# A change to a kernel

A Trainium2 kernel in raw Bass. Each change is traced through the code before it is run; then its result is given, and at the end why.

## The inputs

From the reference program:

~~~python
D_MODEL = 1024
BATCH = 1
SEQ = 512
DEPTH = 2
CHUNK = 64
EPS = 1e-6
N_EVEN = (DEPTH + 1) // 2
N_ODD = DEPTH // 2
A_WIDTH = 512
A_BLOCKS = 8
A_BLOCK = A_WIDTH // A_BLOCKS
CONV_WIDTH = 4
RG_C = 8.0
B_HEADS = 8
B_HEAD_DIM = 64
B_WIDTH = B_HEADS * B_HEAD_DIM
LEFT_CHUNKS = 8
BAND = LEFT_CHUNKS + 1
REL_CLIP = 256
AB_IN = 2 * A_WIDTH + 3 * B_WIDTH
AB_MIX = A_WIDTH + B_WIDTH
C_HEADS = 8
C_DK = 128
C_DV = 128
C_WIDTH = C_HEADS * C_DK
C_IN = 2 * C_HEADS * C_DK + 2 * C_HEADS * C_DV
N_GROUPS = 4
EXPERTS_PER_GROUP = 8
N_EXPERTS = N_GROUPS * EXPERTS_PER_GROUP
TOP_K = 2
D_EXPERT = 512
MOE_BLOCK = 128
kernel_name = "hybrid_rglru_chunkattn_hgrn2_hmoe"
_drawn_inputs = setup_inputs
def setup_inputs(seed: int = 0) -> dict:
    key = jax.random.key(seed)
    ks = jax.random.split(key, 24)
    def nrm(k, shape, scale):
        return jax.random.normal(k, shape, jnp.float32) * scale
    u = jax.random.uniform(ks[11], (N_EVEN, A_WIDTH), jnp.float32, minval=0.9, maxval=0.999)
    log_a = jnp.log(u) / RG_C
    rg_lambda = log_a - jnp.log(-jnp.expm1(log_a))
    return {
        "x": nrm(ks[0], (BATCH, SEQ, D_MODEL), 1.0),
        "norm_mix_g": 1.0 + nrm(ks[1], (DEPTH, D_MODEL), 0.02),
        "norm_ffn_g": 1.0 + nrm(ks[2], (DEPTH, D_MODEL), 0.02),
        "norm_final_g": 1.0 + nrm(ks[3], (D_MODEL,), 0.02),
        "ab_w_in": nrm(ks[4], (N_EVEN, D_MODEL, AB_IN), D_MODEL ** -0.5),
        "ab_conv_w": nrm(ks[5], (N_EVEN, CONV_WIDTH, A_WIDTH), CONV_WIDTH ** -0.5),
        "ab_conv_b": nrm(ks[6], (N_EVEN, A_WIDTH), 0.01),
        "rg_w_a": nrm(ks[7], (N_EVEN, A_BLOCKS, A_BLOCK, A_BLOCK), A_BLOCK ** -0.5),
        "rg_b_a": nrm(ks[8], (N_EVEN, A_WIDTH), 0.01),
        "rg_w_x": nrm(ks[9], (N_EVEN, A_BLOCKS, A_BLOCK, A_BLOCK), A_BLOCK ** -0.5),
        "rg_b_x": nrm(ks[10], (N_EVEN, A_WIDTH), 0.01),
        "rg_lambda": rg_lambda,
        "attn_rel_bias": nrm(ks[12], (N_EVEN, B_HEADS, 2 * REL_CLIP + 1), 0.1),
        "ab_w_out": nrm(ks[13], (N_EVEN, AB_MIX, D_MODEL), AB_MIX ** -0.5),
        "c_w_in": nrm(ks[14], (N_ODD, D_MODEL, C_IN), D_MODEL ** -0.5),
        "c_lb_logits": nrm(ks[15], (N_ODD + 1, C_WIDTH), 0.5),
        "c_norm_g": 1.0 + nrm(ks[16], (N_ODD, C_HEADS * C_DV), 0.02),
        "c_w_out": nrm(ks[17], (N_ODD, C_HEADS * C_DV, D_MODEL), (C_HEADS * C_DV) ** -0.5),
        "moe_router_group": nrm(ks[18], (DEPTH, D_MODEL, N_GROUPS), D_MODEL ** -0.5),
        "moe_router_expert": nrm(ks[19], (DEPTH, D_MODEL, N_EXPERTS), D_MODEL ** -0.5),
        "moe_w_gate": nrm(ks[20], (DEPTH, N_EXPERTS, D_MODEL, D_EXPERT), D_MODEL ** -0.5),
        "moe_w_up": nrm(ks[21], (DEPTH, N_EXPERTS, D_MODEL, D_EXPERT), D_MODEL ** -0.5),
        "moe_w_down": nrm(ks[22], (DEPTH, N_EXPERTS, D_EXPERT, D_MODEL), D_EXPERT ** -0.5),
    }
def setup_inputs(seed=0):
    import zlib
    import numpy as np
    out = dict(_drawn_inputs(seed))
    spreads = {}
    factors = {'norm_final_g': 8.991, 'rg_b_a': 22.563, 'rg_b_x': 5.039, 'c_norm_g': 3.296}
    for name, (base, spread) in spreads.items():
        noise = np.random.default_rng([zlib.crc32(name.encode()), seed]).standard_normal(out[name].shape)
        drawn = base * np.exp(spread * noise) if base else spread * noise
        out[name] = __import__('jax').numpy.asarray(drawn.astype(out[name].dtype))
    for name, factor in factors.items():
        out[name] = (out[name] * factor).astype(out[name].dtype)
    return out
~~~

## The kernel

This version passes the check below. Parts that the changes do not touch are left out, as marked.

~~~python
from contextlib import ExitStack
import math
import numpy as np
import concourse.bass as bass
from concourse import mybir
ALU = mybir.AluOpType
ACT = mybir.ActivationFunctionType
AX = mybir.AxisListType
F32 = mybir.dt.float32
U32 = mybir.dt.uint32
I32 = mybir.dt.int32
P = 128
D = 1024
T = 512
NT = T // P
NC = D // P
# ... lines 17 to 21 left out
HEADS_C = 8
LEVELS = 7
NG, NPG = 4, 8
NE = NG * NPG
# ... lines 26 to 38 left out
SLOTS, SLOT = 9, 8 * 512
# ... lines 40 to 54 left out
    def add(self, job, bank):
        self.jobs[job] = (bank, self.uses[bank])
        self.uses[bank] += 1
# ... lines 58 to 64 left out
def trunk(nc, x, cols, final_g, ab_w_in, rg_w_a, rg_w_x, bias_rev, ab_w_out, c_w_in, c_w_out, router,
          w_gate, w_up, w_down, out):
    with ExitStack() as ctx:
# ... lines 68 to 91 left out
        ring = sb("ring", [P, SLOTS, SLOT])
# ... lines 93 to 131 left out
        def slots(first, count):
            return ring[:, first:first + count, :].rearrange("p a b -> p (a b)")
# ... lines 134 to 138 left out
        xT = low.rearrange("p (c t) -> p c t", c=NC)
        xh = ring[:, 8, :].rearrange("p (t d) -> p t d", t=NT)
        xs = ring[:, 5, :].rearrange("p (t d) -> p t d", t=NT)
        def w_raw(u):
            return ring[:, W_SLOT[u], 0:2048].rearrange("p (c n) -> p c n", c=NC)
        def w_new(u, i):
            return ring[:, W_SLOT[u], 2048 + 512 * i:2560 + 512 * i].rearrange("p (c n) -> p c n", c=KH)
# ... lines 146 to 149 left out
        def kept_sums(u):
            return ring[:, W_SLOT[u], 3584:4096].rearrange("p (b t) -> p b t", b=2)
# ... lines 152 to 161 left out
        x_form = {"1": m0["x1"], "6": m0["x6"], "7": m0["x7"], "11": xT[:, 0:KH, 0:H2], "22": xT[:, KH:NC, H2:T],
                  "3": xT[:, 0:KH, H2:T], "4": xT[:, KH:NC, 0:H2]}
# ... lines 164 to 178 left out
        fin_c = ring[:, 0, D:2 * D]
        hg = ring[:, 3, :].rearrange("p (t d) -> p t d", t=NT)
        more_slots = EXPERT_SLOTS[(NS + 1) % 3]
        xh2 = ring[:, 6, :].rearrange("p (t d) -> p t d", t=NT)
# ... lines 183 to 193 left out
        def yrow(t):
            return ring[:, (2, 8)[t // 2], (t % 2) * 2 * D:(t % 2 + 1) * 2 * D].rearrange("p (k d) -> p k d", k=2)
        filled = [sem(f"filled{b}") for b in range(8)]
        drained = [sem(f"drained{b}") for b in range(8)]
        ring_in = [sem(f"ring_in{s}") for s in range(SLOTS)]
# ... lines 199 to 233 left out
        silu_ready, half_out = sem("silu_ready"), sem("half_out")
# ... lines 235 to 239 left out
        bk = Banks(8)
# ... lines 241 to 245 left out
        def plan_norm(n):
            for t in range(NT):
                for half in range(2):
                    bk.add(("xt", n, t, half), 2 * t + half if n == 0 else moe_bank(0, ADD_BANKS[t][half]))
        def plan_moe(l):
            for nb in range(2):
                for t in range(NT):
                    bk.add(("out", l, t, nb), moe_bank(l, 4 * nb + t))
            for t in range(NT):
                for half in range(2):
                    bk.add(("xt", 2 * l + 1, t, half),
                           moe_bank(l, 2 * (t % 2) + half if t < NT - 1 else 6 - half))
                bk.add(("lg", l, t), moe_bank(l, 4 + t % 2))
                bk.add(("pos", l, t), moe_bank(l, 4 + t % 2))
            bk.add(("gu", l, 1), moe_bank(l, 6))
            bk.add(("tab", l), moe_bank(l, 6))
            for g in range(NE // PICK):
                for b in range(PB):
                    bk.add(("pick", l, g, b), moe_bank(l, b))
            for e in range(NE):
                if e != 1:
                    bk.add(("gu", l, e), moe_bank(l, 3 if e >= NS and e % 2 else 7))
                bk.add(("ht", l, e), moe_bank(l, 4))
                bk.add(("dn", l, e), moe_bank(l, {NS + 1: 2, NS + 3: 7}.get(e, 5)))
            bk.add(("gt", l), moe_bank(l, 6))
            for t in range(NT):
                for nb in range(2):
                    bk.add(("add", l, t, nb), moe_bank(l, ADD_BANKS[t][nb]))
        plan_norm(0)
        for m in range(4):
            bk.add(("v", m), 4 + m)
        for u in range(UNITS):
            for k, job in enumerate(("X", "Y", "Z")):
                bk.add((job, u), 3 * (u % 2) + k)
            bk.add(("Y2", u), 3 * (u % 2) + 1)
        for m in range(4):
            bk.add(("even", m), 6)
            bk.add(("odd", m), 7)
        for n in range(NA + 2):
            for z in range(2):
                if n < NA:
                    bk.add(("S", n, z), z)
                if 1 <= n <= NA:
                    bk.add(("T", n - 1, z), 2 + z)
            if n >= 2:
                bk.add(("O", n - 2), 4 + n % 2)
        plan_moe(0)
        plan_norm(2)
# ... lines 294 to 300 stand in the diff
                    bk.add(("osum", H - 2), 6)
                if 1 <= H <= HEADS_C:
                    for L in (2 * k, 2 * k + 1):
                        bk.add(("lev", H - 1, L), 4 + L % 2)
                    if k == 1:
                        bk.add(("khT", H - 1), 6)
                    if k == 2:
                        bk.add(("dst", H - 1), 6)
        plan_moe(1)
        def wait_full(eng, job):
            b, n = bk.jobs[job]
            eng.wait_ge(filled[b], n + 1)
        def wait_drained(eng, job):
            b, n = bk.jobs[job]
            eng.wait_ge(drained[b], n + 1)
        def drains(ins, job):
            ins.then_inc(drained[bk.jobs[job][0]], 1)
        def bank(job):
            return ps[bk.jobs[job][0]]
        loads = [0] * SLOTS
        w0_in, w1_in, e_in = [], [], []
# ... lines 322 to 328 left out
        for l in range(2):
            if l == 1:
                for i in range(HEADS_C + 2):
                    place(w1_in, (0, 2, 1)[i % 3])
# ... lines 333 to 340 left out
        def wblock(s, n):
            return ring[:, s, :].rearrange("p (c n) -> p c n", c=n)
        block = ctx.enter_context(nc.Block())
        @block.sync
        def _(sp):
            for t in range(NT):
                sp.dma_start(xs[:, t, :], x[0, t * P:(t + 1) * P, :]).then_inc(x_in[t], 16)
            def unit_load(u):
                sp.dma_start(w_raw(u), ab_w_in[0][:, u * 256:(u + 1) * 256].rearrange("(c p) n -> p c n", p=P)
                             ).then_inc(ring_in[W_SLOT[u]], 16)
            def out_load(nb):
                s, _ = w0_in[UNITS + nb]
                sp.dma_start(wblock(s, NC), ab_w_out[0][:, nb * 512:(nb + 1) * 512].rearrange("(c p) n -> p c n", p=P)
                             ).then_inc(ring_in[s], 16)
# ... lines 355 to 405 left out
            def weight_load(l, e, part):
                w, (s, _) = (w_gate, w_up, w_down)[part], e_in[l * NE + e][part]
                sp.dma_start(ring[:, s, :], by_partition(w[l, e:e + 1])).then_inc(ring_in[s], 16)
            def half_load(l, e, part, half):
                w, (s, _), n = (w_gate, w_up, w_down)[part], e_in[l * NE + e][part], SLOT // 2
                sp.dma_start(ring[:, s, half * n:(half + 1) * n],
                             by_partition(w[l, e:e + 1])[:, half * n:(half + 1) * n]
                             ).then_inc(half_in[e, part] if half == 0 and (e, part) in HALVES else ring_in[s], 16)
            def moe_loads(l):
# ... lines 415 to 422 left out
                else:
                    wait_full(sp, ("c", HEADS_C - 1, 3))
                    weight_load(l, 2, 0)
                    sp.wait_ge(y_ready, HEADS_C)
# ... lines 427 to 434 left out
                def piece(e, lo, hi):
                    for part in range(2):
                        w, (s, _) = (w_gate, w_up)[part], e_in[l * NE + e][part]
                        sp.dma_start(ring[:, s, lo * 512:hi * 512], by_partition(w[l, e:e + 1])[:, lo * 512:hi * 512]
                                     ).then_inc(ring_in[s], 16)
# ... lines 440 to 449 left out
                for e in (3, 4):
                    wait_full(sp, ("dn", l, e - 3))
# ... lines 452 to 456 left out
                wait_full(sp, ("dn", l, 2))
                weight_load(l, 5, 2)
                for e in range(6, NS):
# ... lines 460 to 462 left out
                    wait_full(sp, ("dn", l, e - 3))
# ... lines 464 to 468 left out
                for e in (NS, NS + 1):
                    wait_full(sp, ("dn", l, e - 3))
# ... lines 471 to 476 left out
                wait_full(sp, ("dn", l, NS - 1))
                weight_load(l, NS + 2, 2)
                wait_full(sp, ("dn", l, NS))
                half_load(l, NS + 3, 2, 0)
                half_load(l, NS + 3, 2, 1)
            def more_loads(l):
# ... lines 483 to 485 left out
                with sp.If(more > 0):
                    with sp.Fori(0, NE) as e:
                        srcs = [by_partition(w[l, bass.ds(e, 1)]) for w in (w_gate, w_up, w_down)]
                        sp.wait_ge(o["pe"], e * (4 * (BLOCKS - 1)) + 1)
                        for s, src in zip(more_slots, srcs):
                            sp.dma_start(ring[:, s, :], src).then_inc(o["w"], 16)
                    sp.wait_ge(o["pe"], NE * 4 * (BLOCKS - 1) + 1)
            def rows_back(l):
                sp.wait_ge(ov_done, l + 1)
                back = y_d[l].rearrange("(k t p) d -> t p k d", k=2, t=NT)
                for t in range(NT):
                    wait_full(sp, ("gu" if t < 2 else "dn", l, NS + 1))
# ... lines 498 to 501 left out
            for i, (s, _) in enumerate(w1_in):
                if i == 1:
                    sp.wait_ge(h_ready, 4)
                if i == 2:
                    wait_full(sp, ("dn", 0, NE - 1))
                if i >= 3:
                    wait_full(sp, ("c", i - 3, 3))
                if i < HEADS_C:
                    sp.dma_start(ring[:, s, :], c_w_in[i]).then_inc(ring_in[s], 16)
                else:
                    nb = i - HEADS_C
                    sp.dma_start(wblock(s, NC), c_w_out[0][:, nb * 512:(nb + 1) * 512]
                                 .rearrange("(c p) n -> p c n", p=P)).then_inc(ring_in[s], 16)
# ... lines 515 to 529 left out
        def _(pe):
            def opens(job):
                b, n = bk.jobs[job]
                if n > 0:
                    pe.wait_ge(drained[b], n)
                return ps[b]
            def fills(ins, job):
                ins.then_inc(filled[bk.jobs[job][0]], 1)
            def turn_rows(n, tiles=range(NT)):
                for t in tiles:
                    pe.wait_ge(xh_ready, n // 2 * NT + t + 1)
                    src = xh if n == 0 else xh2
                    for half in range(2):
                        job = ("xt", n, t, half)
                        dst = opens(job)
                        for c in range(4):
                            mm = nc.tensor.transpose(dst[:, c * P:(c + 1) * P],
                                                     src[:, t, (half * 4 + c) * P:(half * 4 + c + 1) * P], ident[:])
                        fills(mm, job)
            def xT_ready(n, tiles=range(NT)):
                for t in tiles:
                    for half in range(2):
                        wait_drained(pe, ("xt", n, t, half))
            def out_part(l, block, y, t, nb, c):
                s, k = block
                job = ("out", l, t, nb)
                if c == 0:
                    pe.wait_ge(ring_in[s], 16 * k)
                    opens(job)
                mm = nc.tensor.matmul(bank(job)[:], y[:, c, t * P:(t + 1) * P], wblock(s, NC)[:, c, :],
                                      start=(c == 0), stop=(c == NC - 1))
                if c == NC - 1:
                    fills(mm, job)
            def out_proj(l, blocks, y, begun):
# ... lines 564 to 566 left out
                        out_part(l, blocks[0], y, t, 0, c)
                for t in range(NT):
                    for c in range(begun[1][t], NC):
                        out_part(l, blocks[1], y, t, 1, c)
                        if t > 0 and c == 1:
                            turn_raw(l, t - 1)
                        if t > 0 and c == 3:
                            logits(l, t - 1)
                    if t > 0:
                        positions(l, t - 1)
                pick_first(l, 0, range(0, 4))
                turn_raw(l, NT - 1)
# ... lines 579 to 586 stand in the diff
                for z in range(2):
                    mm = nc.tensor.matmul(dst[64 * z:64 * z + 64], a[:, 64 * z:64 * z + 64], b, start=start, stop=stop)
                return mm
            def turn_raw(l, t):
                n = 2 * l + 1
                for nb in range(2):
                    wait_drained(pe, ("out", l, t, nb))
                for half in range(2):
                    job = ("xt", n, t, half)
                    dst = opens(job)
                    for c in range(4):
                        mm = nc.tensor.transpose(dst[:, c * P:(c + 1) * P], h_cols(t, half * 4 + c), ident[:])
                    fills(mm, job)
            def logits(l, t):
# ... lines 601 to 604 left out
                dst = opens(("lg", l, t))
                for c in range(NC):
                    mm = halves(dst[:, 0:NG + NE], hx["hT"][:, c, :], rt[:, l, c, :], c == 0, c == NC - 1)
                fills(mm, ("lg", l, t))
            def positions(l, t):
                pe.wait_ge(one_hot, l * NT + t + 1)
                dst = opens(("pos", l, t))
# ... lines 612 to 614 left out
                fills(mm, ("pos", l, t))
            def pick_first(l, t, cs=range(NC)):
                pe.wait_ge(sel_ready, (l * (NE // PICK + 3)) + t + 1)
                n = PICK * CAP
                for c in cs:
                    job = ("pick", l, 0, c // CB)
                    if t == 0 and c % CB == 0:
                        opens(job)
                    mm = halves(bank(job)[:, (c % CB) * n:(c % CB + 1) * n], h_cols(t, c), hx["sel"][:, t, :],
                                t == 0 and c % CB == 0, t == NT - 1 and c % CB == CB - 1)
                    if t == NT - 1 and c % CB == CB - 1:
                        fills(mm, job)
            def pick(l, g, b, steps):
                job, n = ("pick", l, g, b), PICK * CAP
                if steps[0] == 0:
                    pe.wait_ge(sel_ready, (l * (NE // PICK + 3)) + 3 + g + 1)
                    opens(job)
                for i in steps:
                    c, t = i // NT, i % NT
                    mm = halves(bank(job)[:, c * n:(c + 1) * n], h_cols(t, CB * b + c), me["sel"][:, t, 0:n],
                                i == 0, i == CB * NT - 1)
                if steps[-1] == CB * NT - 1:
                    fills(mm, job)
            def project_values():
                for i in range(4):
                    pe.wait_ge(v_in[i], 16)
                    for m in range(4):
                        job = ("v", m)
                        if i == 0:
                            opens(job)
                        if i % 2 == 0:
                            wait_drained(pe, ("xt", 0, m, i // 2))
                        for c in (2 * i, 2 * i + 1):
                            mm = nc.tensor.matmul(bank(job)[:], xT[:, c, m * P:(m + 1) * P], wblock(V_SLOT, NC)[:, c, :],
                                                  start=(c == 0), stop=(c == NC - 1))
                        if i == 3:
                            fills(mm, job)
# ... lines 652 to 656 left out
            def unit_main(u, first=True, rest=True):
                if first:
                    s, k = w0_in[u]
                    pe.wait_ge(ring_in[s], 16 * k)
                    X = opens(("X", u))
# ... lines 662 to 664 left out
                    fills(product(X[:, H2:T], u, "2", "11", False, True), ("X", u))
                if rest:
                    if u == 0:
                        pe.wait_ge(x_formed, 5)
                    Y = opens(("Y", u))
                    product(Y[:, 0:H2], u, "11", "3", True, False)
                    fills(product(Y[:, H2:T], u, "22", "4", False, True), ("Y", u))
                    Z = opens(("Z", u))
                    pe.wait_ge(forms_ready, 5 * u + 5)
                    fills(product(Z[:, 0:H2], u, "1", "1", True, True), ("Z", u))
            def unit_late(u):
                Y = opens(("Y2", u))
                product(Y[:, 0:H2], u, "6", "6", False, False, True)
                fills(product(Y[:, H2:T], u, "7", "7", False, True, True), ("Y2", u))
            def gates(m):
# ... lines 680 to 682 left out
                even, odd = opens(("even", m)), opens(("odd", m))
                low_rows, high_rows = slice(0, 64), slice(64, P)
                for w, cols_even, cols_odd in ((m0["wa"], low_rows, high_rows), (m0["wx"], high_rows, low_rows)):
                    for dst, rows, part in ((even, low_rows, cols_even), (odd, high_rows, cols_odd)):
                        mm = nc.tensor.matmul(dst[part], w[rows, m, rows], m0["xc"][rows, m, :], start=True, stop=True)
                        if w is m0["wx"]:
                            fills(mm, ("even" if rows is low_rows else "odd", m))
            def scores(n):
# ... lines 691 to 696 left out
                for a, b in zip(cuts, cuts[1:]):
                    for z in range(2):
                        part = slice(64 * z, 64 * z + 64)
                        if a == 0:
                            opens(("S", n, z))
                        mm = nc.tensor.matmul(bank(("S", n, z))[:, a:b], m0["q"][part, pair, i * P:(i + 1) * P],
                                              m0["k"][part, pair, a:b], start=True, stop=True)
                        if b == N:
                            fills(mm, ("S", n, z))
            def turn_probs(n):
                i = n % NT
                pe.wait_ge(prob_ready, n + 1)
                for z in range(2):
                    dst = opens(("T", n, z))
# ... lines 711 to 713 left out
                    fills(mm, ("T", n, z))
            def values(n):
# ... lines 716 to 721 left out
                dst = opens(("O", n))
# ... lines 723 to 728 left out
                fills(mm, ("O", n))
            pe.wait_ge(made, 1)
            turn_rows(0)
# ... lines 732 to 793 left out
            def slot_table(l):
                pe.wait_ge(slots_hot, l + 1)
                dst = opens(("tab", l))
# ... lines 797 to 800 left out
                fills(mm, ("tab", l))
            def first_gate_up(l):
                for e in range(2):
                    for s, k in e_in[l * NE + e][0:2]:
                        pe.wait_ge(ring_in[s], 16 * k)
                    opens(("gu", l, e))
# ... lines 807 to 812 left out
                    fills(mm, ("gu", l, e))
            def turn(l, e):
                wait_drained(pe, ("gu", l, e))
                opens(("ht", l, e))
                pe.sem_inc(turning, 1)
                fills(turn_hidden(l), ("ht", l, e))
            def out_rows(l, e):
                s, k = e_in[l * NE + e][2]
                pe.wait_ge(ring_in[s], 16 * k)
                wait_drained(pe, ("ht", l, e))
                opens(("dn", l, e))
                fills(down(l, EXPERT_SLOTS[e % 3]), ("dn", l, e))
            def expert(l, e):
                g, q = e // PICK, e % PICK
                if e >= 2:
                    three = EXPERT_SLOTS[e % 3]
                    for s, k in e_in[l * NE + e][0:2]:
                        pe.wait_ge(ring_in[s], 16 * k)
                    opens(("gu", l, e))
# ... lines 832 to 837 left out
                    fills(gate_up(l, three, g % 2, q, range(4, 8)), ("gu", l, e))
# ... lines 839 to 847 left out
            def last_gate_up(l, e, cs):
                for part in range(2):
                    if cs[0] == 0 and (e, part) in HALVES:
                        pe.wait_ge(half_in[e, part], 16 * (l + 1))
                    else:
                        s, k = e_in[l * NE + e][part]
                        pe.wait_ge(ring_in[s], 16 * k)
                if cs[0] == 0:
                    opens(("gu", l, e))
                mm = gate_up(l, EXPERT_SLOTS[e % 3], (e // PICK) % 2, e % PICK, cs, 3 if e % 2 else 7)
                if cs[-1] == NC - 1:
                    fills(mm, ("gu", l, e))
            def last_turn(l, e):
                wait_drained(pe, ("gu", l, e))
                opens(("ht", l, e))
                pe.sem_inc(turning, 1)
                fills(turn_hidden(l), ("ht", l, e))
            def last_down(l, e, cs):
                if cs[0] == 0 and (e, 2) in HALVES:
                    pe.wait_ge(half_in[e, 2], 16 * (l + 1))
                else:
                    s, k = e_in[l * NE + e][2]
                    pe.wait_ge(ring_in[s], 16 * k)
                if cs[0] == 0:
                    wait_drained(pe, ("ht", l, e))
                    opens(("dn", l, e))
                mm = down(l, EXPERT_SLOTS[e % 3], cs, {NS + 1: 2, NS + 3: 7}.get(e, 5), inner(e))
                if cs[-1] == FC - 1:
                    fills(mm, ("dn", l, e))
# ... lines 877 to 898 left out
                late_turn(l)
                last_down(l, c, range(0, 3))
                last_turn(l, d)
                last_down(l, c, range(3, 4))
                last_down(l, d, range(0, 2))
                last_down(l, d, range(2, 4))
            def late_turn(l):
                pe.wait_ge(late_ready, 2 * l + 1)
                dst = opens(("gt", l))
                for t in range(NT):
                    mm = nc.tensor.transpose(dst[:, t * P:(t + 1) * P], late_sel[:, t, :], ident[:])
                fills(mm, ("gt", l))
# ... lines 911 to 916 stand in the diff
                    dst = opens(job)
                    mm = nc.tensor.matmul(dst[:], late_pick[:, t * P:(t + 1) * P],
                                          me["rows"][:, 1, nb * 512:(nb + 1) * 512], start=True, stop=(t < NT - 2))
                    if t < NT - 2:
                        fills(mm, job)
            def add_rows(l, t, ks):
                pe.wait_ge(late_ready, 2 * l + 2)
                pe.wait_ge(yrow_in[t], 16 * (l + 1))
                for nb in range(2):
                    for k in ks:
                        mm = nc.tensor.matmul(bank(("add", l, t, nb))[:], diag[:, k if t == NT - 1 else 2, :],
                                              yrow(t)[:, k, nb * 512:(nb + 1) * 512], start=False, stop=(k == ks[-1]))
                    fills(mm, ("add", l, t, nb))
            def more_blocks(l):
# ... lines 931 to 933 left out
                with pe.If(more > 0):
                    wait_drained(pe, ("dn", l, NS + 1))
# ... lines 936 to 955 left out
                            pe.sem_inc(turning, 1)
                            turn_hidden(l).then_inc(o["pe"], 1)
                            pe.wait_ge(o["dve"], n * 4 + 3)
                            down(l, more_slots).then_inc(o["pe"], 1)
                    pe.wait_ge(o["dve"], NE * per_e * 4)
            def moe(l):
                pick_first(l, 3)
                first_gate_up(l)
                for e in range(NS):
                    expert(l, e)
                last_experts(l)
                for t in range(NT - 1):
# ... lines 968 to 975 stand in the diff
                    pe.wait_ge(ring_in[s], 16 * n)
                w = ring[:, s, :].rearrange("p (c k n) -> p c k n", c=NC, k=4)
# ... lines 978 to 986 stand in the diff
                fills(mm, ("c", H, k))
            def level(H, L):
                if L == 0:
                    wait_drained(pe, ("c", H, 1))
                    pe.wait_ge(kk_ready, H + 1)
                    a, b = m1["kk"][:, H % 2, :], m1["q"][:, H % 2, :]
                else:
                    pe.wait_ge(qk_ready, H * LEVELS + L)
                    a = b = m1["qk"][:, L % 2, :]
                dst = opens(("lev", H, L))
                for j in range(NT):
                    for z in range(2 if L != 1 else 1):
# ... lines 999 to 1003 left out
                fills(mm, ("lev", H, L))
            def turn_keys(H):
                pe.wait_ge(kh_ready, H + 1)
                dst = opens(("khT", H))
                for j in range(NT - 1):
                    mm = nc.tensor.transpose(dst[:, j * P:(j + 1) * P], m1["dl"][:, j, :], ident[:])
                fills(mm, ("khT", H))
            def chunk_states(H):
                wait_drained(pe, ("khT", H))
                wait_drained(pe, ("c", H, 2))
                dst = opens(("dst", H))
                for j in range(NT - 1):
                    sl = slice(j * P, (j + 1) * P)
                    mm = halves(dst[:, sl], m1["kh"][:, j, :], m1["v"][:, H % 2, sl], True, True)
                fills(mm, ("dst", H))
            def head_out(H):
                wait_drained(pe, ("lev", H, LEVELS))
                if H < 2:
                    pe.wait_ge(attn_zero, H + 1)
                wait_drained(pe, ("dst", H))
                pe.wait_ge(qe_ready, H + 1)
                dst = opens(("o", H))
                for j in range(NT):
                    sl = slice(j * P, (j + 1) * P)
                    mm = halves(dst[:, sl], m1["v"][:, H % 2, sl], m1["attn"][:, H % 2, sl], True, j == 0)
                    if j > 0:
                        mm = halves(dst[:, sl], m1["st"][:, H % 2, (j - 1) * P:j * P], m1["qe"][:, H % 2, sl], False, True)
                fills(mm, ("o", H))
            def head_sum(H):
# ... lines 1033 to 1041 stand in the diff
                    if k == 0 and H == HEADS_C + 1:
                        pe.wait_ge(y_ready, HEADS_C - 1)
                        for t in range(NT):
                            out_part(1, w1_in[8], m1["y"], t, 0, HEADS_C - 2)
                    if k == 0 and H >= 2:
                        head_out(H - 2)
                    if k == 1 and H == HEADS_C + 1:
                        for c in range(3):
                            out_part(1, w1_in[9], m1["y"], 0, 1, c)
                    if k == 1 and H >= 2:
                        head_sum(H - 2)
                    if H == HEADS_C:
                        pe.wait_ge(y_ready, HEADS_C - 2)
                        for c in range(HEADS_C - 2):
                            out_part(1, w1_in[8], m1["y"], k, 0, c)
                    if 1 <= H <= HEADS_C:
# ... lines 1058 to 1063 left out
            for c in range(3, HEADS_C - 1):
                out_part(1, w1_in[9], m1["y"], 0, 1, c)
            pe.wait_ge(y_ready, HEADS_C)
            out_proj(1, w1_in[8:10], m1["y"], ([HEADS_C - 1] * NT, [HEADS_C - 1, 0, 0, 0]))
            moe(1)
        @block.scalar
        def _(act):
# ... lines 1071 to 1074 left out
                A(std[:, n, t:t + 1], ss[:, n, t:t + 1], ACT.Sqrt, bias=eps_t[:, 0:1], scale=1.0 / D
                  ).then_inc(std_ready, 1)
            def norm_x():
                act.dma_start(vec[:], cols).then_inc(vec_in, 16)
                act.wait_ge(eps_made, 1)
                A(warm[:], eps_t[:], ACT.Sqrt).then_inc(act_step, 1)
                for t in range(NT):
                    act.wait_ge(x_in[t], 16)
                    square(0, t, xs[:, t, :], xh[:, t, :])
                act.wait_ge(vec_in, 16)
                take_turned(0, 1)
            def norm_mid():
                for t in range(NT):
# ... lines 1088 to 1094 stand in the diff
                    job = ("xt", n, t, half)
                    wait_full(act, job)
                    for c in range(4):
                        k = half * 4 + c
                        ins = A(xT[:, k, t * P:(t + 1) * P], bank(job)[:, c * P:(c + 1) * P], ACT.Copy,
                                scale=at["mix_g"][:, (n // 2) * NC + k:(n // 2) * NC + k + 1])
                    drains(ins, job)
            def final_norm():
                for t in range(NT):
                    for nb in range(2):
                        wait_drained(act, ("add", 1, t, nb))
                    square(4, t, h[:, t, :], junk2)
# ... lines 1107 to 1115 left out
            def copy_raw(l, t):
                job = ("xt", 2 * l + 1, t, 1)
                wait_full(act, job)
                drains(A(hx["hT"][:, 4:8, :], bank(job)[:].rearrange("p (c t) -> p c t", c=4), ACT.Copy), job)
# ... lines 1120 to 1138 left out
            for m in range(4):
                wait_full(act, ("v", m))
                drains(A(m0["v"][:, m, :], bank(("v", m))[:], ACT.Copy), ("v", m))
            def keep_sums(u):
                job = ("X", u)
                wait_full(act, job)
                drains(A(kept_sums(u), bank(job)[:].rearrange("p (b t) -> p b t", b=2), ACT.Copy,
                         scale=0.125 if u // 2 * 2 == UNIT_OF["q"] else 1.0), job)
            def gate_values(m):
                for job, r_rows, i_from, i_to in (("even", slice(0, 64), slice(64, P), slice(0, 64)),
# ... lines 1149 to 1153 left out
                    drains(A(m0["i"][i_to, m, :], bank((job, m))[i_from, :], ACT.Sigmoid, bias=bx_turned[i_from, m:m + 1]),
# ... lines 1155 to 1182 left out
            for n in range(NA + 1):
# ... lines 1184 to 1190 left out
                if n >= 1:
                    q = n - 1
                    N = (q % NT + 1) * P
                    for z in range(2):
# ... lines 1195 to 1197 left out
                        drains(A(m0["pt"][:, 2 * (q % 2) + z, 0:N], bank(("T", q, z))[:, 0:N], ACT.Copy), ("T", q, z))
# ... lines 1199 to 1207 left out
            def out_rows(l, e):
                wait_full(act, ("dn", l, e))
# ... lines 1210 to 1213 left out
                A(half_row(me["rows"][0:CAP, e % 2, :], 0), chunked(bank(("dn", l, e))[0:CAP, :]), ACT.Copy
                  ).then_inc(half_out, 1)
            def keep_rows(l, e, nb):
                wait_full(act, ("dn", l, e))
                return A(half_row(late_rows(e), nb), chunked(bank(("dn", l, e))[64 * nb:64 * nb + ROW, :]), ACT.Copy)
            def last_experts(l):
                a, b, c, d = range(NS, NE)
                silu(l, a)
                silu(l, b)
                out_rows(l, a)
                out_rows(l, b)
                more_blocks(l)
                silu(l, c)
                silu(l, d)
                act.wait_ge(ov_done, l + 1)
                wait_full(act, ("gt", l))
                drains(A(late_pick, bank(("gt", l))[:], ACT.Copy), ("gt", l))
# ... lines 1231 to 1237 stand in the diff
                o = ov[l]
                with act.If(more > 0):
                    with act.Fori(0, NE * (BLOCKS - 1)) as n:
                        act.wait_ge(o["pe"], n * 4 + 3)
                        A(me["silu"][64:64 + CAP, :], ps[moe_bank(l, 7)][0:CAP, :], ACT.Silu).then_inc(o["act"], 1)
                        act.wait_ge(o["pe"], n * 4 + 5)
                        A(half_row(me["rows"][0:CAP, 0, :], 0), chunked(ps[moe_bank(l, 5)][0:CAP, :]), ACT.Copy
                          ).then_inc(o["act"], 1)
            def moe(l):
                mixer_end(l)
                silu(l, 0)
                silu(l, 1)
# ... lines 1250 to 1260 left out
            for H in range(HEADS_C + 2):
                new, G, O = H < HEADS_C, H - 1, H - 2
                core, outp = 0 <= G < HEADS_C, O >= 0
# ... lines 1264 to 1273 left out
                if new:
# ... lines 1275 to 1278 left out
                    drains(A(m1["f"], bank(("c", H, 0))[:], ACT.Sigmoid), ("c", H, 0))
# ... lines 1280 to 1292 left out
                if outp:
# ... lines 1294 to 1296 left out
                    drains(A(m1["rs"], bank(("osum", O))[:], ACT.Ln, bias=eps_t[:, 0:1], scale=1.0 / P), ("osum", O))
                    wait_drained(act, ("osum", O))
                    A(m1["rs"], m1["rs"], ACT.Exp, scale=-0.5).then_inc(rs_ready, 1)
                if core:
# ... lines 1301 to 1303 left out
                    drains(A(m1["kh"].rearrange("p a b -> p (a b)"), bank(("khT", G))[:, 0:3 * P], ACT.Copy), ("khT", G))
                    exp_level(G, 5)
                    exp_level(G, 6)
                if new:
                    wait_full(act, ("c", H, 2))
                    drains(A(m1["v"][:, H % 2, :], bank(("c", H, 2))[:], ACT.Copy), ("c", H, 2))
                if core:
                    exp_level(G, 7)
                if new:
# ... lines 1313 to 1317 left out
                    drains(A(m1["q"][:, H % 2, :], bank(("c", H, 1))[:], ACT.Silu), ("c", H, 1))
                    wait_full(act, ("c", H, 3))
                    drains(A(m1["sg"][:, H % 2, :], bank(("c", H, 3))[:], ACT.Silu), ("c", H, 3))
# ... lines 1321 to 1323 left out
        def _(pool):
# ... lines 1325 to 1365 left out
            def unit_forms(u):
                slot, n = w0_in[u]
                pool.wait_ge(ring_in[slot], 16 * n)
# ... lines 1369 to 1385 left out
            def moe(l):
                pool.wait_ge(table_ready, l + 1)
                pool.wait_ge(zero_out, 32)
                for e in range(NK):
                    wait_drained(pool, ("dn", l, e))
# ... lines 1391 to 1429 left out
            for H in range(HEADS_C + 1):
                new, G = H < HEADS_C, H - 1
# ... lines 1432 to 1463 left out
        def _(dve):
# ... lines 1465 to 1475 left out
            def turned_rows(n, t):
                gain = at["mix_g"]
                for half in range(2):
# ... lines 1479 to 1481 left out
                    drains(v.tensor_tensor(xT[:, half * 4:half * 4 + 4, t * P:(t + 1) * P],
                                           bank(job)[:].rearrange("p (c t) -> p c t", c=4),
                                           gain[:, c0:c0 + 4].unsqueeze(2).broadcast_to([P, 4, P]), ALU.mult), job)
            def add_out(l, nb, t):
# ... lines 1486 to 1488 left out
                drains(v.tensor_tensor(hh, chunked(bank(job)[:]), hh, ALU.add), job)
            def copy_raw(l, t):
                job = ("xt", 2 * l + 1, t, 0)
                wait_full(dve, job)
                drains(v.tensor_copy(hx["hT"][:, 0:4, :], bank(job)[:].rearrange("p (c t) -> p c t", c=4)), job)
            def choose(l, t):
# ... lines 1495 to 1508 left out
                drains(v.tensor_scalar(ex[:, t, 0:NG], lg, col(0), None, ALU.subtract), job)
# ... lines 1510 to 1530 left out
            def place_tile(l, t):
                job = ("pos", l, t)
                wait_full(dve, job)
                drains(v.scalar_tensor_tensor(out=slot_key[:, t, :], in0=bank(job)[:, 0:NE], scalar=1.0,
# ... lines 1535 to 1573 left out
            B11, B12 = xT[:, 0:KH, 0:H2], xT[:, 0:KH, H2:T]
            B21, B22 = xT[:, KH:NC, 0:H2], xT[:, KH:NC, H2:T]
# ... lines 1576 to 1613 left out
            def unit_out(u):
                first = 2 * (u % 2)
                if u < 2:
                    xa = ring[:, 8, :]
# ... lines 1618 to 1629 left out
            def unit_mid(u):
# ... lines 1631 to 1633 left out
                drains(v.scalar_tensor_tensor(out=unit_out(u)[0], in0=like(u, two(bank(job)[:])),
                                              scalar=0.125 if u // 2 == 2 else 1.0, in1=like(u, kept_sums(u)),
                                              op0=ALU.mult, op1=ALU.add), job)
            def unit_rest(u):
# ... lines 1638 to 1643 left out
                ins = v.scalar_tensor_tensor(out=m0["u"][:, 1, :], in0=bank(job)[:, 0:H2], scalar=sc,
                                             in1=kept_sums(u)[:, 0, :], op0=ALU.mult, op1=ALU.subtract)
                drains(ins, job)
            def unit_ends(u):
# ... lines 1648 to 1652 left out
                for part in ((slice(0, 1), slice(1, 2)) if u // 2 == 2 else (slice(0, 2),)):
                    ins = v.scalar_tensor_tensor(out=out[:, part], in0=src[:, part], scalar=sc, in1=rest[:, part],
                                                 op0=ALU.mult, op1=ALU.add)
                drains(ins, job)
# ... lines 1657 to 1661 left out
            def convolve(m):
# ... lines 1663 to 1666 left out
                for j in (1, 2, 3):
                    ins = v.scalar_tensor_tensor(out=xc, in0=m0["xa"][:, m, j:j + T], scalar=taps[j], in1=xc,
# ... lines 1669 to 1711 left out
            for n in range(NA + 3):
                if n < NA:
                    pair, N = n // NT, (n % NT + 1) * P
                    for z in range(2):
# ... lines 1716 to 1723 left out
                        drains(v.tensor_tensor_reduce(m0["s"][:, 2 * (n % 3) + z, 0:N], bank(("S", n, z))[:, 0:N],
# ... lines 1725 to 1735 left out
                if n >= 3:
# ... lines 1737 to 1739 left out
                    drains(v.tensor_copy(m0["y"][:, 4 + pair, i * P:(i + 1) * P][:, ::-1], bank(("O", q))[:, 0:P]),
# ... lines 1741 to 1744 left out
            def take_pick(l, g, b):
# ... lines 1746 to 1750 left out
                drains(v.tensor_tensor(me["xgT"][:, g % 2, CB * b:CB * b + CB, :],
# ... lines 1752 to 1757 left out
            def slot_lists(l):
# ... lines 1759 to 1764 left out
                for k in range(2):
                    ins = v.tensor_tensor(me["A"][:, k, :, :], iota[:, 0:CAP].unsqueeze(1).broadcast_to([P, NT, CAP]),
                                          place1[:, k, :].unsqueeze(2).broadcast_to([P, NT, CAP]), ALU.is_equal)
                ins.then_inc(slots_hot, 1)
            def row_table(l):
# ... lines 1770 to 1774 left out
                drains(v.tensor_copy(tab[:, 0, :], bank(job)[0:CAP, 0:NE]), job)
# ... lines 1776 to 1793 left out
            def out_rows(l, e):
                dve.wait_ge(half_out, l * NE + e + 1)
                if e >= 2:
                    dve.wait_ge(scattered[e % 2], 16 * (l * (NK // 2) + e // 2))
                drains(v.tensor_copy(half_row(me["rows"][0:CAP, e % 2, :], 1), chunked(bank(("dn", l, e))[64:64 + CAP, :])),
                       ("dn", l, e))
            def hidden(l, e):
# ... lines 1801 to 1803 left out
                drains(hidden_rows(l, 6 if e == 1 else 7), ("gu", l, e))
            def dve_expert(l, e):
# ... lines 1806 to 1811 left out
                if e > 0:
                    wait_full(dve, ("dn", l, e - 1))
                drains(v.tensor_copy(me["hT"], ps[moe_bank(l, 4)][:, 0:FC * CAP]), ("ht", l, e))
# ... lines 1815 to 1820 left out
                if e == 3:
                    gate_values(l)
                if e == 4:
                    late_gates(l)
                out_rows(l, e)
                if e > 1 and q == PICK - 1 and g + 2 < NE // PICK:
                    selections(l, g + 2)
            def last_hidden(l, e):
                dve.wait_ge(silu_ready, l * NE + e + 1)
                wait_full(dve, ("ht", l, e - 1))
                drains(hidden_rows(l, 3 if e % 2 else 7), ("gu", l, e))
            def last_turned(l, e):
                wait_full(dve, ("ht", l, e))
# ... lines 1834 to 1840 stand in the diff
                last_hidden(l, a)
                last_turned(l, a)
                take_pick(l, NK // PICK, 0)
                last_hidden(l, b)
                last_turned(l, b)
                take_pick(l, NK // PICK, 1)
                out_rows(l, a)
                out_rows(l, b)
                more_blocks(l)
                dve.wait_ge(scattered[0], 16 * (l + 1) * (NK // 2))
                late_selections(l).then_inc(late_ready, 1)
                for k in range(2):
                    v.tensor_scalar(diag[:, k, :], ident[:], gates[:, k, NT - 1:NT], None, ALU.mult)
                v.tensor_scalar(diag[:, 2, :], ident[:], gates[:, 0, NT - 2:NT - 1], None, ALU.mult
                                ).then_inc(late_ready, 1)
                last_hidden(l, c)
                last_turned(l, c)
                last_hidden(l, d)
# ... lines 1859 to 1864 stand in the diff
                        st.then(v.scalar_tensor_tensor(out=dst.unsqueeze(2), in0=me["B"][:, k, :, NK + i:NK + i + 1],
                                                       scalar=0.5, in1=gates[:, k, :].unsqueeze(2), op0=ALU.is_gt,
                                                       op1=ALU.mult))
                    st.then(v.tensor_tensor(late[:, i, :], late[:, i, :], late[:, 2, :], ALU.add))
            def late_selections(l):
                for i in range(2):
                    for t in range(NT):
                        ins = v.tensor_scalar(late_sel[:, t, ROW * i:ROW * i + ROW], iota[:],
                                              slot_key[:, t, NK + i:NK + i + 1], late[:, i, t:t + 1],
                                              ALU.is_equal, ALU.mult)
                return ins
            def more_blocks(l):
# ... lines 1877 to 1880 left out
                with dve.If(more > 0):
# ... lines 1882 to 1885 left out
                    with dve.Fori(0, per_e) as b:
# ... lines 1887 to 1889 left out
                        for k in range(2):
                            ins = v.tensor_tensor(me["A"][:, k, :, :], iota[:, 0:CAP].unsqueeze(1).broadcast_to([P, NT, CAP]),
# ... lines 1892 to 1944 left out
            def add_late(l, t):
                for nb in range(2):
# ... lines 1947 to 1949 left out
                    drains(v.tensor_tensor(hh, bank(job)[:], hh, ALU.add), job)
# ... lines 1951 to 2005 left out
            def take_level(G, L):
# ... lines 2007 to 2010 left out
                if L == 0:
# ... lines 2012 to 2015 left out
                    for z in range(2):
                        part = slice(64 * z, 64 * z + 64)
                        ins = v.tensor_tensor(dst[part, :, part], src[part, :, part],
                                              ident[part, part].unsqueeze(1).broadcast_to([64, NT, 64]), ALU.mult)
                    drains(ins, job)
                elif L == 1:
# ... lines 2022 to 2024 left out
                    drains(ins, job)
                else:
                    wait_drained(dve, ("lev", G, L - 1))
                    drains(v.copy_predicated(dst, masks[:, L - 1, :].bitcast(U32).unsqueeze(1).broadcast_to([P, NT, P]), src), job)
            for H in range(HEADS_C + 2):
                new, G, O = H < HEADS_C, H - 1, H - 2
                core, outp = 0 <= G < HEADS_C, O >= 0
# ... lines 2032 to 2053 left out
                if outp:
                    dve.wait_ge(rs_ready, O + 1)
                    wait_full(dve, ("o", O))
                    drains(v.tensor_tensor(m1["rs"], bank(("o", O))[:], m1["rs"], ALU.mult), ("o", O))
# ... lines 2058 to 2060 left out
                if core:
# ... lines 2062 to 2075 left out
                    drains(v.scalar_tensor_tensor(out=stt[:, 2 * P:3 * P], in0=stt[:, P:2 * P],
# ... lines 2077 to 2085 left out
def kernel(**inputs):
# ... lines 2087 to 2100 left out
    c_in = a["c_w_in"][0].reshape(NC, P, 4, HEADS_C, P)[:, :, [1, 0, 2, 3]].transpose(3, 1, 0, 2, 4)
    feeds = {
        "x": a["x"], "cols": cols, "final_g": a["norm_final_g"], "ab_w_in": a["ab_w_in"], "rg_w_a": a["rg_w_a"],
        "rg_w_x": a["rg_w_x"], "bias_rev": a["attn_rel_bias"][0][:, ::-1], "ab_w_out": a["ab_w_out"],
        "c_w_in": c_in.reshape(HEADS_C, P, -1), "c_w_out": a["c_w_out"], "router": router,
# ... lines 2106 to 2118 left out
~~~

## The check

Each version is built for the chip and then run in the instruction-level simulator with its race detector on. The run must end, and the outputs must be finite and agree with the reference within bounds. A version can fail by a data race, a semaphore race, a deadlock, NaN or inf, wrong values, a read of memory that it has not written, or a refusal by the build. The simulator fills memory that was never written with NaN and refuses most reads of bytes that still belong to an earlier tile.

## Change 1, to the kernel above

~~~diff
--- before.py
+++ after.py
@@ -294,7 +294,7 @@
         for H in range(HEADS_C + 2):
             for k in range(4):
                 if H < HEADS_C:
-                    bk.add(("c", H, k), k)
+                    bk.add(("c", H, k), 7 if (H, k) == (0, 2) else k)
                 if k == 0 and H >= 2:
                     bk.add(("o", H - 2), 7)
                 if k == 1 and H >= 2:
@@ -579,8 +579,9 @@
                 pick_first(l, 0, range(4, 8))
                 logits(l, NT - 1)
                 pick_first(l, 1)
+                pick_first(l, 2, range(0, 4))
                 positions(l, NT - 1)
-                pick_first(l, 2)
+                pick_first(l, 2, range(4, 8))
             def h_cols(t, c):
                 return h[:, t, c * P:(c + 1) * P]
             def halves(dst, a, b, start, stop):
@@ -911,6 +912,7 @@
             def late_add(l, t):
                 for e in range(NK, NE):
                     wait_drained(pe, ("dn", l, e))
+                pe.wait_ge(half_out, (l + 1) * NE)
                 wait_drained(pe, ("gt", l))
                 for nb in range(2):
                     job = ("add", l, t, nb)
@@ -968,8 +970,16 @@
                     late_add(l, t)
                 add_rows(l, NT - 2, (0,))
                 late_add(l, NT - 1)
+                if l == 0:
+                    turn_rows(2, (0,))
                 add_rows(l, NT - 1, (0, 1))
             moe(0)
+            def proj_v(H, t):
+                w = ring[:, w1_in[H][0], :].rearrange("p (c k n) -> p c k n", c=NC, k=4)
+                for c in range(NC):
+                    mm = halves(bank(("c", H, 2))[:, t * P:(t + 1) * P], xT[:, c, t * P:(t + 1) * P], w[:, c, 2, :],
+                                c == 0, c == NC - 1)
+                return mm
             def proj1(H, k):
                 s, n = w1_in[H]
                 if k == 0:
@@ -978,9 +988,7 @@
                 dst = opens(("c", H, k))
                 if k == 2:
                     for t in range(NT):
-                        for c in range(NC):
-                            mm = halves(dst[:, t * P:(t + 1) * P], xT[:, c, t * P:(t + 1) * P], w[:, c, k, :],
-                                        c == 0, c == NC - 1)
+                        mm = proj_v(H, t)
                 else:
                     for c in range(NC):
                         mm = nc.tensor.matmul(dst[:], w[:, c, k, :], xT[:, c, :], start=(c == 0), stop=(c == NC - 1))
@@ -1033,9 +1041,19 @@
                 pe.wait_ge(osq_ready, H + 1)
                 dst = opens(("osum", H))
                 fills(nc.tensor.matmul(dst[:], ones[:], m1["sq"][:], start=True, stop=True), ("osum", H))
-            turn_rows(2)
-            xT_ready(2)
-            for H in range(HEADS_C + 2):
+            turn_rows(2, (1,))
+            s, n = w1_in[0]
+            pe.wait_ge(ring_in[s], 16 * n)
+            opens(("c", 0, 2))
+            for t in range(NT):
+                xT_ready(2, (t,))
+                mm = proj_v(0, t)
+                if t + 2 < NT:
+                    turn_rows(2, (t + 2,))
+            fills(mm, ("c", 0, 2))
+            for k in (0, 1, 3):
+                proj1(0, k)
+            for H in range(1, HEADS_C + 2):
                 for k in range(4):
                     if H < HEADS_C:
                         proj1(H, k)
@@ -1088,7 +1106,9 @@
                     for nb in range(2):
                         wait_drained(act, ("add", 0, t, nb))
                     square(2, t, h[:, t, :], junk2)
-                take_turned(2, 0)
+                    if t == NT - 2:
+                        wait_full(act, ("add", 0, NT - 1, 1))
+                        take_turned(2, 0)
                 take_turned(2, 1)
             def take_turned(n, t):
                 for half in range(2):
@@ -1231,7 +1251,6 @@
                 A(warm[:], eps_t[:], ACT.Sqrt).then_inc(act_step, 1)
                 keep_rows(l, c, 0).then_inc(half_out, 1)
                 keep_rows(l, d, 0).then_inc(half_out, 1)
-                drains(keep_rows(l, d, 1), ("dn", l, d))
             def more_blocks(l):
                 act.wait_ge(flag_ready, l + 1)
                 more = act.value_load(flag[0:1, l:l + 1], min_val=0, max_val=1)
@@ -1834,7 +1853,7 @@
                 wait_full(dve, ("dn", l, e - 2 if e >= NS + 2 else NS - 1))
                 drains(v.tensor_copy(inner(e), ps[moe_bank(l, 4)][:, 0:FC * CAP]), ("ht", l, e))
             def keep_rows(l, e):
-                dve.wait_ge(half_out, l * NE + e + 1)
+                wait_full(dve, ("dn", l, e))
                 drains(v.tensor_copy(half_row(late_rows(e), 1), chunked(bank(("dn", l, e))[64:64 + ROW, :])), ("dn", l, e))
             def last_experts(l):
                 a, b, c, d = range(NS, NE)
@@ -1859,6 +1878,7 @@
                 last_turned(l, d)
                 dve.wait_ge(scattered[1], 16 * (l + 1) * (NK // 2))
                 keep_rows(l, c)
+                keep_rows(l, d)
             def late_gates(l):
                 for i in range(2):
                     for k, dst in ((0, late[:, i, :]), (1, late[:, 2, :])):
~~~

### Trace

**Step 1, the hunks.**
- Plan: `("c", 0, 2)` moves from PSUM bank 2 to bank 7.
- `out_proj`: half of `pick_first(l, 2)` goes before `positions(l, NT - 1)`.
- `late_add`: adds a PE wait on `half_out` for (l+1)*NE.
- `moe`: `turn_rows(2, (0,))` is issued before `add_rows(l, NT - 1, (0, 1))` for l = 0.
- `proj_v` and `proj1`: the value projection is factored out per tile.
- Head loop: tile 1 is turned, `c(0,2)` opens, and tiles are projected and turned alternately. Then k = 0, 1, 3 run, and the loop starts at H = 1.
- ACT `norm_mid`: `take_turned(2, 0)` moves between the squares of tiles 2 and 3, behind a wait on `("add", 0, NT - 1, 1)`.
- ACT `last_experts`: drops its read of the second half of `dn(d)` and that drain.
- DVE: `keep_rows` waits on filled instead of `half_out`, and now also serves d.

**Step 2, bank 7 counting.** `jobs` stores (bank, n), and opening waits for drained[b] >= n. Could an unissued job hold up `opens(("c", 0, 2))`? Jobs planned earlier on bank 7 include the `add` job on that bank and the `xt` job of norm 2 there. The PE has issued `xt` tiles 0 and 1 by then, but not 2 and 3. If `ADD_BANKS` puts tile 2 or 3 on bank 7, this deadlocks. `ADD_BANKS` and `moe_bank` are left out, so nothing printed shows the clash. The next user, `("o", 0)`, comes at H = 2, after `c(0,2)` in both plan and issue order. `c(1,2)` is back on bank 2, behind that bank's earlier `xt` job. Every printed consumer of the value product uses `bank(("c", H, 2))` and the matching `wait_full`/`drains`, so all move together.

**Step 3, early turn of tile 0.** `turn_rows(2, (0,))` waits for `xh_ready` >= 1*4+0+1 = 5. Does that depend on the later `add_rows(l, 3)`? `late_add` fills the tile 0 adds itself (`if t < NT - 2: fills`), so DVE can drain them. ACT then runs `square(2, 0, ...)`, which needs only the tile 0 drains. The DVE order between normalising tile 0 and adding tile 3 is left out, and so is whether tiles 0 and 3 share an add bank. With a per-tile DVE order and distinct banks the wait is satisfied. The open accumulation of tile 3 (`start=False`) survives a transpose into another bank, because a clear covers only its own bank and quadrants, as the Trainium skill's PSUM page says.

**Step 4, ACT order.** After square 2, ACT waits for `add(0,3,1)` filled. The PE fills it in `add_rows(0, 3)`, which sits behind the tile 0 turn. That turn needs square 0, not `take_turned`, so no cycle appears. Square 2 needs the drains of `add(0,2)`, and those matmuls are also issued earlier. Next, could writing `xT[:, k, 0:128]` damage an operand still being read, since `xT` is a view of `low`? The filled count for nb = 1 follows every add matmul. Matmuls complete in program order, so all PE reads of `diag`, `late_pick` and the rows are over. DVE's `diag` writes precede `late_ready`, which those matmuls waited for. Square 3 now writes `junk2` after this tile of `xT` is filled, and the place of `junk2` is left out. No overlap can be asserted.

**Step 5, the interleaved projection.**
- t = 0: `xT_ready` waits on `xt(2,0)` drains from ACT. Sixteen half-matmuls follow, then tile 2 is turned (`xh_ready` >= 7).
- t = 1: ACT reaches `take_turned(2, 1)` after square 3. That needs the tile 3 adds, already issued. Tile 3 is turned next (`xh_ready` >= 8).
- t = 2 and t = 3: they wait for the remaining drains, then one fill is given.

Each tile's columns form a complete group, c = 0..7, before the next group clears the bits. Clearing loses no partial sum, since finished data is not erased. Partition halves 0..63 and 64..127 lie in different quadrants. The weight wait `ring_in[s] >= 16 * n` stands ahead of the first `proj_v`.

**Step 6, removed H = 0 trip.** The other printed bodies demand H >= 1, H >= 2 or H near `HEADS_C`, so only projections were lost, and 0, 1, 3 are reissued. `proj1(0, k)` for k = 0, 1, 3 opens banks 0, 1 and 3 after all turns. SP reloads the slot of head 0 once `("c", 0, 3)` is filled. That is the last head 0 job, hence after every read of the slot, `proj_v` included. All tiles of `xT` have been awaited by then, so the whole-width products read complete data.

**Step 7, the expert tail.** Banks of the last `dn` jobs: c on `moe_bank(l, 5)`, d on `moe_bank(l, 7)`. ACT reads `64 * nb` with nb = 0, partitions 0..ROW-1. DVE reads 64..64+ROW-1, now possibly at the same time. ROW fits below 64, because two ROW-wide pieces fill the 128-wide `late_sel`. Is this a bank collision? The PSUM page states that different quadrants of one bank run clean, so the parallel reads are legal. Destination halves 0 and 1 are disjoint.

The DVE drain no longer implies that ACT has finished. Bank reuse and the PE read of `me["rows"][:, 1, ...]` therefore need another guard, `pe.wait_ge(half_out, (l + 1) * NE)`. Every expert gives one increment per layer: `out_rows` below NK, `keep_rows(l, c, 0)` and `keep_rows(l, d, 0)` for the last two. `more_blocks` increments `o["act"]` instead. The thresholds are 32 and 64, all from one engine, hence no ambiguity. ACT reaches them after `gt`, issued earlier on the PE. The DVE half is covered by the `dn` drains. No drain is lost: d had one on ACT and now has one on DVE. `scattered[1]` precedes both DVE writes.

**Step 8, early pick.** `pick_first(l, 2, range(0, 4))` wants `sel_ready` of tile 2 before `pos(3)` is issued. Selection 2 rests on `pos(2)`, issued in the loop at t = 3, and selection 1 was already needed before `positions(l, 3)`. A DVE stream that placed tile 3 before selecting tile 2 would stall, but those lines are left out. The column order 0..3 then 4..7 is kept, so the start and stop flags fall on the same matmuls.

**Step 9, weighing.** No printed line yields a fault. The largest remaining doubt is a deadlock through unseen bank numbers or DVE order, then an overlap of `junk2` with `xT`. The riskiest new access is the PE read of the late rows, half written by ACT, and the new `half_out` wait closes it. The early `xT` write is closed by the `add(0,3,1)` wait. A pass is expected.

Verdict before the run: it passes the check (chance of passing: 73 in 100).

### Result

The version passed the check. It also gave the right result on a Trainium2 chip.

## Why change 1 passed

A near version failed with a data race:

~~~text
RaceCondition: Single-core race (core 0)
WRITE(sb_work) without proper synchronization with prior op READ(sb_work) which is PE instruction #2633, but this WRITE is only synchronized with PE instructions through #2630.
Prior Instruction I-4120 :  PE Matmult out=[dt.float32@ps5_set:[[512, 128], [1, 512]]] in=[dt.float32@sb_ring_set+35328:[[36864, 128], [1, 512]], dt.float32@sb_work_set+2976:[[8832, 128], [1, 128]]] start_tensor_calc=False stop_tensor_calc=False tile_size=(128, 128) tile_position=(0, 0) 
[cut]
~~~

From that version to this one:

~~~diff
--- before.py
+++ after.py
@@ -295,5 +295,5 @@
             for k in range(4):
                 if H < HEADS_C:
-                    bk.add(("c", H, k), k)
+                    bk.add(("c", H, k), 7 if (H, k) == (0, 2) else k)
                 if k == 0 and H >= 2:
                     bk.add(("o", H - 2), 7)
@@ -1107,5 +1107,6 @@
                         wait_drained(act, ("add", 0, t, nb))
                     square(2, t, h[:, t, :], junk2)
-                    if t == 1:
+                    if t == NT - 2:
+                        wait_full(act, ("add", 0, NT - 1, 1))
                         take_turned(2, 0)
                 take_turned(2, 1)
~~~

The early turn of tile 0 is the fragile place. ACT's `take_turned(2, 0)` writes `xT`, a view of `low`, while the PE may still run `add_rows(l, NT - 1, (0, 1))`. ACT now first does `wait_full(act, ("add", 0, NT - 1, 1))`. That fill sits on the last nb = 1 matmul. The Trainium skill's TensorE page says matmuls complete in program order, so every `diag` read of the tile 3 adds is over.

The near version called `take_turned(2, 0)` at `if t == 1:` without that wait. Its message names a PE read of ring offset 35328. This is 8 × 4096 + 2560, and 2560 = 2048 + 512, so it is `yrow(3)`, k = 0, nb = 1. The 128-wide operand in sb_work is then `diag[:, 0, :]`, and neither start nor stop is set, as for k = 0 of two. The writer was ordered only through PE #2630, three short of #2633. The writer's line is cut; it is likely the ACT copy into `xT`.

The rule, from the message and the code: a write by one engine needs a wait that covers another engine's last read of those bytes. Tile 0's own add drains and transpose fill do not cover tile 3's adds. The bank 7 choice for `("c", 0, 2)` does not order this pair.

The trace in hindsight. Step 4 decided it: it asked whether the `xT` write could hit `diag` still being read, and closed it with the nb = 1 fill. Step 9 ranks the late rows as riskiest, but also names the `xT` write and its wait. 

Steps 2, 3, 4, 7 and 8 rested partly on left-out lines: `ADD_BANKS` and `moe_bank`, DVE's order, the place of `junk2`, NK and ROW. The simulator pass settles that no deadlock or reported race came from them there. The chip gave the right result in its run.

To carry over. When a copy that reuses scratch bytes is moved ahead of the end of a matmul series, find the last matmul reading those bytes and check that the writer waits on that matmul's own fill or a later matmul's, since waits on its own tile's jobs may stop short of it.
